# A change to a kernel

A Trainium2 kernel in Tile. Each change is traced through the code before it is run; then its result is given, and at the end why.

## The inputs

From the reference program:

~~~python
D_MODEL = 1024
BATCH = 1
SEQ = 512
DEPTH = 2
HEAD_DIM = 64
N_HEADS_TOTAL = D_MODEL // HEAD_DIM
N_HEADS_A = N_HEADS_TOTAL // 4
N_HEADS_B = N_HEADS_TOTAL // 4
N_HEADS_C = N_HEADS_TOTAL // 2
N_KV_C = N_HEADS_C // 4
N_IDX_HEADS = 4
IDX_DIM = HEAD_DIM
TOPK_MAX = 256
WINDOW = 128
BLOCK = 128
ROPE_THETA = 10000.0
NORM_EPS = 1e-6
MIX_WIDTH = N_HEADS_TOTAL * HEAD_DIM
D_FF = -(-8 * D_MODEL // (3 * 256)) * 256
_COLS = (N_HEADS_A * HEAD_DIM, HEAD_DIM, HEAD_DIM,
         N_IDX_HEADS * IDX_DIM, IDX_DIM, N_IDX_HEADS,
         N_HEADS_B * HEAD_DIM, N_HEADS_B * HEAD_DIM, N_HEADS_B * HEAD_DIM,
         N_HEADS_C * HEAD_DIM, N_KV_C * HEAD_DIM, N_KV_C * HEAD_DIM)
IN_COLS = sum(_COLS)
CHUNK = 64
Q_BLOCK = 128
RMS_EPS = 1e-6
SUBLN_EPS = 1e-5
D_MIX = D_MODEL
D_FF_2 = 4 * D_MODEL
DA_WIDTH = D_MIX // 4
DA_V = 64
DA_HEADS = DA_WIDTH // DA_V
DA_QK = DA_V // 2
MLA_WIDTH = D_MIX // 4
MLA_V = 64
MLA_HEADS = MLA_WIDTH // MLA_V
MLA_NOPE = 64
def setup_inputs(seed=0):
    out = dict(first_inputs(seed))
    for name, value in second_inputs(seed + 1).items():
        if name != "x":
            out[name + "_2"] = value
    return out
def setup_inputs(seed=0):
    import zlib
    import numpy as np
    out = dict(_drawn_inputs(seed))
    spreads = {}
    factors = {'ln1': 3.907,
     'ln2': 6.288,
     'qn_a': 8.0,
     'kn_a': 8.0,
     'qn_c': 8.0,
     'kn_c': 8.0,
     'sinks': 22.199,
     'g_out': 5.52,
     'norm_g_2': 16.191,
     'diff_lambda_2': 8.0,
     'diff_subln_g_2': 200.0,
     'mla_q_norm_g_2': 64.0,
     'mla_kv_norm_g_2': 60.127,
     'conv_b_2': 60.176,
     'ssm_norm_g_2': 64.0,
     'b_ada_2': 3.57,
     'a_log_2': 2.69,
     'd_skip_2': 64.0}
    for name, (base, spread) in spreads.items():
        noise = np.random.default_rng([zlib.crc32(name.encode()), seed]).standard_normal(out[name].shape)
        drawn = base * np.exp(spread * noise) if base else spread * noise
        out[name] = jnp.asarray(drawn.astype(out[name].dtype))
    for name, factor in factors.items():
        out[name] = (out[name] * factor).astype(out[name].dtype)
    return out
~~~

## The kernel

This version passes the check below. Parts that the changes do not touch are left out, as marked.

~~~python
import math
from contextlib import ExitStack
import numpy as np
import concourse.bass as bass
import concourse.tile as tile
from concourse import mybir
from concourse._compat import with_exitstack
F32 = mybir.dt.float32
F32R = mybir.dt.float32r
BF16 = mybir.dt.bfloat16
I32 = mybir.dt.int32
AF = mybir.ActivationFunctionType
ALU = mybir.AluOpType
AX = mybir.AxisListType
P = 128
D = 1024
S = 512
NB = 4
KT = 8
DEPTH = 2
FF1 = 2816
FF2 = 4096
NF1 = FF1 // P
NF2 = FF2 // P
NSEL = 128
BIG = 1.0e30
EPS = 1e-6
A_CHUNKS = (("idx", 324), ("dsa", 384), ("sbv", 512), ("sbqk", 512), ("swq", 512))
B_CHUNKS = (("mla", 424), ("aqk", 512), ("vz", 384), ("zz", 384))
CHUNK1 = 8
CHUNK2 = 8
def _col_layout():
    names = []
    for l in range(DEPTH):
        names += [(f"ln1_{l}", 8), (f"ln2_{l}", 8), (f"bmod_{l}", 48), (f"gout_{l}", 8)]
    for l in range(DEPTH):
        names += [(f"bada_{l}", 48)] + [(f"ng{i}_{l}", 8) for i in range(4)]
        names += [(f"qng_{l}", 2), (f"kvng_{l}", 1), (f"woutg_{l}", 8), (f"convw_{l}", 24), (f"convb_{l}", 6)]
    off, o = {}, 0
    for n, w in names:
        off[n] = (o, w)
        o += w
    return off, o
def _row_layout():
    names = []
    for l in range(DEPTH):
        names += [(f"qna_{l}", 64), (f"kna_{l}", 64), (f"qnc_{l}", 64), (f"knc_{l}", 64), (f"sinks_{l}", 8)]
    for l in range(DEPTH):
        names += [(f"lam_{l}", 128), (f"dtb_{l}", 8), (f"alog_{l}", 8), (f"dskip_{l}", 8)]
    off, o = {}, 0
    for n, w in names:
        off[n] = (o, w)
        o += w
    return off, o
COLS, NCOLS = _col_layout()
ROWS, NROWS = _row_layout()
CONST_W = {"ident": 128, "cm": 512, "swm": 256, "sbm": 128, "tgt": 128, "tle": 128, "cosd": 256, "sins": 256,
           "invf": 16}
def _const_offsets():
    off, o = {}, 0
    for n, w in CONST_W.items():
        off[n] = (o, w)
        o += w
    return off, o
COFF, NCONST = _const_offsets()
# ... lines 66 to 68 left out
    def put(n, a):
        o, w = COFF[n]
        c[:, o:o + w] = a
    put("ident", np.eye(P, dtype=np.float32))
    cm = np.zeros((P, 512), np.float32)
    cm[:, 384:] = np.where(q[None, :] <= q[:, None], 0.0, -BIG)
    put("cm", cm)
    k2 = np.arange(2 * P)
    diff = q[:, None] + P - k2[None, :]
    put("swm", np.where((diff >= 0) & (diff < P), 0.0, -BIG))
    put("sbm", np.where(q[None, :] < q[:, None], 0.0, -BIG))
    put("tgt", (q[:, None] > q[None, :]).astype(np.float32))
    put("tle", (q[:, None] <= q[None, :]).astype(np.float32))
    inv = (1.0 / (np.float32(10000.0) ** (np.arange(0, 64, 2, dtype=np.float32) / np.float32(64)))).astype(np.float32)
    ang = (np.arange(S, dtype=np.float32)[:, None] * inv[None, :]).astype(np.float32)
    cos = np.cos(ang.astype(np.float64)).astype(np.float32).reshape(NB, P, 32)
    sin = np.sin(ang.astype(np.float64)).astype(np.float32).reshape(NB, P, 32)
    put("cosd", np.concatenate([cos, cos], -1).transpose(1, 0, 2).reshape(P, 256))
    put("sins", np.concatenate([-sin, sin], -1).transpose(1, 0, 2).reshape(P, 256))
    inv2 = (1.0 / (np.float32(10000.0) ** (np.arange(0, 32, 2, dtype=np.float32) / np.float32(32)))).astype(np.float32)
    put("invf", np.broadcast_to(inv2, (P, 16)))
    return c
class Net:
    def __init__(self, ctx, tc, io):
        self.tc, self.nc, self.io = tc, tc.nc, io
        ep = ctx.enter_context
        self.cp = ep(tc.tile_pool(name="const", bufs=1))
        self.xp = ep(tc.tile_pool(name="xres", bufs=1))
        self.hp = ep(tc.tile_pool(name="hT", bufs=2))
        self.wp = ep(tc.tile_pool(name="w", bufs=4))
        self.mp = ep(tc.tile_pool(name="mod", bufs=2))
        self.gp = ep(tc.tile_pool(name="grow", bufs=2))
        self.p4 = ep(tc.tile_pool(name="s4", bufs=9))
        self.p2 = ep(tc.tile_pool(name="s2", bufs=17))
        self.sm = ep(tc.tile_pool(name="small", bufs=16))
        self.ps = ep(tc.tile_pool(name="ps", bufs=6, space=bass.MemoryType.PSUM))
        self.po = ep(tc.tile_pool(name="po", bufs=2, space=bass.MemoryType.PSUM))
        self.dp = ep(tc.tile_pool(name="dr", bufs=2, space=bass.MemoryType.DRAM))
        self.uid = 0
        self.bgq = []
        self.setup()
    def nm(self, s):
        self.uid += 1
        return f"{s}_{self.uid}"
    def t4(self, shape=(P, 1024), dt=F32, name="t4"):
        return self.p4.tile(list(shape), dt, tag="s4", name=self.nm(name))
    def t2(self, shape=(P, 512), dt=F32, name="t2"):
        return self.p2.tile(list(shape), dt, tag="s2", name=self.nm(name))
    def tiny(self, shape, dt=F32, name="sm"):
        return self.sm.tile(list(shape), dt, tag="sm", name=self.nm(name))
    def bank(self, name="ps"):
        return self.ps.tile([P, 512], F32, tag="ps", name=self.nm(name))
    def obank(self, name="po"):
        return self.po.tile([P, 512], F32, tag="po", name=self.nm(name))
    def col(self, name):
        o, w = COLS[name]
        return self.cols[:, o:o + w]
    def row(self, name):
        o, w = ROWS[name]
        return self.rows[:, o:o + w]
    def const(self, name):
        o, w = COFF[name]
        return self.consts[:, o:o + w]
    def mm3(self, out, lh, ll, rh, rl, start, stop):
        mm = self.nc.tensor.matmul
        mm(out, lh, rh, start=start, stop=False)
        mm(out, lh, rl, start=False, stop=False)
        mm(out, ll, rh, start=False, stop=stop)
    def power(self, out, in_, p):
        n = in_.shape[-1]
        ex = {-0.5: self.exm}[p]
        self.nc.gpsimd.tensor_tensor(out, in_, ex[:, :n], op=ALU.pow)
    def setup(self):
        nc, io = self.nc, self.io
        self.x = [self.xp.tile([P, D], F32, name=f"x{t}") for t in range(NB)]
        for t in range(NB):
            nc.sync.dma_start(self.x[t], io["x"][t * P:(t + 1) * P, :])
        self.cols = self.cp.tile([P, NCOLS], F32, name="cols")
        nc.sync.dma_start(self.cols, io["cols"])
        self.consts = self.cp.tile([P, NCONST], F32, name="consts")
        nc.sync.dma_start(self.consts, io["consts"])
        self.rows = self.cp.tile([P, NROWS], F32, name="rows")
        r = io["rows"]
        nc.sync.dma_start(self.rows, bass.AP(tensor=r.tensor, offset=r.offset, ap=[[0, P], [1, NROWS]]))
        self.ident = self.const("ident")
        self.identb = self.cp.tile([P, P], BF16, name="identb")
        nc.vector.tensor_copy(self.identb, self.ident)
        self.sbmb = self.cp.tile([P, 4 * P], BF16, name="sbmb")
        nc.vector.tensor_copy(self.sbmb.rearrange("p (h n) -> p h n", n=P),
                              self.const("sbm")[:, None, :].to_broadcast([P, 4, P]))
        self.exm = self.cp.tile([P, 16], F32, name="exm")
        nc.vector.memset(self.exm, -0.5)
        self.modscr = self.cp.tile([P, D], F32, name="modscr")
        self.csil = {}
    def cond(self, blk):
        if blk in self.csil:
            return self.csil[blk]
        nc = self.nc
        c = self.io["c" if blk == 0 else "c2"]
        t = self.cp.tile([P, D], F32, tag="csil", name=self.nm("csil"))
        nc.sync.dma_start(t, bass.AP(tensor=c.tensor, offset=c.offset, ap=[[0, P], [1, D]]))
        nc.scalar.activation(t, t, AF.Silu)
        self.csil[blk] = t
        return t
    def mod_tile(self, lay, f):
        nc = self.nc
        blk = lay // DEPTH
        cs = self.cond(blk)
        m = self.mods[lay]
        w = self.mp.tile([P, D], F32, tag="modw", name=self.nm("modw"))
        nc.sync.dma_start(w, self.io["wmod"][lay, f])
        nc.vector.scalar_tensor_tensor(self.modscr, w, 1.0, cs, op0=ALU.mult, op1=ALU.mult, accum_out=m[:, f:f + 1])
    def mod_group(self, lay, g):
        nc = self.nc
        m = self.mods[lay]
        blk, l = divmod(lay, DEPTH)
        b = self.col(("bmod_%d" if blk == 0 else "bada_%d") % l)[:, g * 8:g * 8 + 8]
        mg = m[:, g * 8:g * 8 + 8]
        nc.vector.tensor_add(mg, mg, b)
        if g in (1, 4):
            gn = {(0, 1): "ln1_%d", (0, 4): "ln2_%d", (1, 1): "ng0_%d", (1, 4): "ng2_%d"}[blk, g] % l
            nc.vector.scalar_tensor_tensor(mg, mg, 1.0, self.col(gn), op0=ALU.add, op1=ALU.mult)
        elif g in (2, 5) and blk == 1:
            nc.vector.tensor_mul(mg, mg, self.col(("ng1_%d" if g == 2 else "ng3_%d") % l))
    def mod_list(self, lay, groups):
        out = []
        for g in groups:
            for i in range(8):
                out.append(lambda f=g * 8 + i: self.mod_tile(lay, f))
                if i == 7:
                    f0 = out.pop()
                    out.append(lambda f0=f0, g=g: (f0(), self.mod_group(lay, g)))
        return out
    def new_mods(self, lay):
        self.mods[lay] = self.cp.tile([P, 48], F32, tag=f"mods{lay % 2}", name=self.nm("mods"))
    def bg(self, n):
        for _ in range(n):
            if self.bgq:
                self.bgq.pop(0)()
    def gate_row(self, lay, g):
        nc = self.nc
        pt = self.bank("gr")
        nc.tensor.transpose(pt[:8, :P], self.mods[lay][:, g * 8:g * 8 + 8], self.ident)
        s = self.t2(name="gr")[:8, :P]
        nc.vector.tensor_copy(s, pt[:8, :P])
        d = self.dp.tile([8, P], F32, tag="gd", name=self.nm("gd"))
        nc.sync.dma_start(d, s)
        r = self.gp.tile([P, D], F32, tag="grow", name=self.nm("grow"))
        nc.sync.dma_start(r, bass.AP(tensor=d.tensor, offset=d.offset, ap=[[0, P], [1, D]]))
        return r
    def unit(self, src, n, gains=None, prio=600):
        nc = self.nc
        with self.tc.high_priority(offset=prio):
            raw = self.wp.tile([P, 1024], F32, tag="raw", name=self.nm("raw"))
            nc.sync.dma_start(raw[:, :n], src[:, :n])
            hi = self.wp.tile([P, 1024], F32R, tag="whi", name=self.nm("whi"))
            lo = self.wp.tile([P, 1024], F32R, tag="wlo", name=self.nm("wlo"))
            if gains is None:
                nc.scalar.copy(hi[:, :n], raw[:, :n])
                nc.vector.tensor_sub(lo[:, :n], raw[:, :n], hi[:, :n].bitcast(F32))
            else:
                w = n // len(gains)
                for i, g in enumerate(gains):
                    a = slice(i * w, (i + 1) * w)
                    nc.scalar.activation(hi[:, a], raw[:, a], AF.Copy, scale=g)
                    nc.vector.scalar_tensor_tensor(lo[:, a], raw[:, a], g, hi[:, a].bitcast(F32),
                                                   op0=ALU.mult, op1=ALU.subtract)
        return hi, lo
    def hl(self):
        h = self.hp.tile([P, NB, KT, P], F32R, tag="hT", name=self.nm("hThi"))
        l = self.hp.tile([P, NB, KT, P], F32R, tag="hT", name=self.nm("hTlo"))
        return h, l
    def norm_T(self, lay, ga, gb):
# ... lines 242 to 244 left out
        for t in range(NB):
            xs = self.t4(name="xs")
            ss = self.tiny([P, 1])
            nc.scalar.activation(xs, self.x[t], AF.Square, accum_out=ss)
            r = self.tiny([P, 1])
            nc.gpsimd.tensor_scalar(r, ss, 1.0 / D, EPS, op0=ALU.mult, op1=ALU.add)
            self.power(r, r, -0.5)
            nc.vector.tensor_scalar_mul(xs, self.x[t], r)
            for h in range(2):
# ... lines 254 to 258 left out
                for k in range(4):
                    kk = h * 4 + k
                    a = m[:, ga * 8 + kk:ga * 8 + kk + 1]
                    b = m[:, gb * 8 + kk:gb * 8 + kk + 1]
                    sl = slice(k * P, (k + 1) * P)
                    if k % 2 == 0:
                        nc.vector.tensor_scalar(v[:, sl], pt[:, sl], a, b, op0=ALU.mult, op1=ALU.add)
                    else:
                        nc.scalar.activation(v[:, sl], pt[:, sl], AF.Identity, scale=a, bias=b)
                hs = hh[:, t, h * 4:h * 4 + 4, :].rearrange("p k n -> p (k n)")
                ls = hlo[:, t, h * 4:h * 4 + 4, :].rearrange("p k n -> p (k n)")
# ... lines 270 to 272 left out
    def proj(self, src, base, ncols, hT, consume, gains=None, bg=0):
        ps = [self.bank("pj") for _ in range(NB)]
        hh, hlo = hT
        for u in range(4):
            wh, wl = self.unit(src[base + u], 2 * ncols, gains=gains and gains[2 * u:2 * u + 2])
            for t in range(NB):
                for i in range(2):
                    k = 2 * u + i
                    self.mm3(ps[t][:, :ncols], hh[:, t, k, :], hlo[:, t, k, :], wh[:, i * ncols:(i + 1) * ncols],
                             wl[:, i * ncols:(i + 1) * ncols], k == 0, k == KT - 1)
            self.bg(bg)
        for t in range(NB):
            consume(t, ps[t])
    def rope(self, src, nh, C, Sn, half, out, eng=None):
        nc = self.nc
        w = 2 * half
        t1 = self.t2(name="rp1")[:, :nh * w].rearrange("p (h d) -> p h d", d=w)
        t2 = self.t2(name="rp2")[:, :nh * w].rearrange("p (h d) -> p h d", d=w)
        nc.vector.tensor_tensor(t1, src, C[:, None, :].to_broadcast([P, nh, w]), op=ALU.mult)
        nc.vector.tensor_tensor(t2[:, :, :half], src[:, :, half:], Sn[:, None, :half].to_broadcast([P, nh, half]),
                                op=ALU.mult)
        nc.vector.tensor_tensor(t2[:, :, half:], src[:, :, :half], Sn[:, None, half:].to_broadcast([P, nh, half]),
                                op=ALU.mult)
        (eng or nc.vector).tensor_tensor(out, t1, t2, op=ALU.add)
    def rstd(self, src, nh, w, out, eps=EPS):
        nc = self.nc
        sq = self.t2(name="sq")
        nc.scalar.activation(sq[:, :nh * w], src, AF.Square)
        nc.vector.tensor_reduce(out, sq[:, :nh * w].rearrange("p (h d) -> p h d", d=w), axis=AX.X, op=ALU.add)
        nc.gpsimd.tensor_scalar(out, out, 1.0 / w, eps, op0=ALU.mult, op1=ALU.add)
        self.power(out, out, -0.5)
    def transposes(self, pairs, bank):
        for i, ap in enumerate(pairs):
            self.nc.tensor.transpose(bank[:, i * P:(i + 1) * P], ap, self.ident)
    def finish(self, o, t, c0, yT, nh=4, sums=None, eps=EPS, gain=1.0, norm=True):
# ... lines 308 to 332 left out
    def put_yT(self, y, n, t, c0, yT):
        nc = self.nc
        yh, yl = yT
        pt = self.bank("yt")
        nk = n // P
        self.transposes([y[:, i * P:(i + 1) * P] for i in range(nk)], pt)
        k0 = c0 // P
        hs = yh[:, t, k0:k0 + nk, :].rearrange("p k n -> p (k n)")
        ls = yl[:, t, k0:k0 + nk, :].rearrange("p k n -> p (k n)")
        nc.scalar.copy(hs, pt[:, :n])
        nc.vector.tensor_sub(ls, pt[:, :n], hs.bitcast(F32))
    def b1_attention(self, lay, hT):
        nc, tc, io = self.nc, self.tc, self.io
# ... lines 346 to 348 left out
        def gained(gname):
            g = self.row(gname)
            tt = self.t2(name="gt")
            Ct = tt[:, 0:256].rearrange("p (t d) -> p t d", d=64)
            St = tt[:, 256:512].rearrange("p (t d) -> p t d", d=64)
            nc.gpsimd.tensor_tensor(Ct, cosd, g[:, None, :].to_broadcast([P, NB, 64]), op=ALU.mult)
            nc.gpsimd.tensor_tensor(St[:, :, :32], sins[:, :, :32], g[:, None, 32:].to_broadcast([P, NB, 32]),
                                    op=ALU.mult)
            nc.gpsimd.tensor_tensor(St[:, :, 32:], sins[:, :, 32:], g[:, None, :32].to_broadcast([P, NB, 32]),
                                    op=ALU.mult)
            return Ct, St
        W = io["win1"]
# ... lines 361 to 364 left out
        def take_idx(t, ps):
            r = self.t2(name="ri")
            src = ps[:, :320].rearrange("p (h d) -> p h d", d=64)
            self.rope(src, 5, cosd[:, t, :], sins[:, t, :], 32, r[:, :320].rearrange("p (h d) -> p h d", d=64))
            nc.vector.tensor_copy(r[:, 320:384], r[:, 256:320])
            nc.vector.tensor_copy(wi[:, t, :], ps[:, 320:324])
            pt = self.bank("it")
            self.transposes([r[:, 0:128], r[:, 128:256], r[:, 256:384]], pt)
            nc.scalar.copy(qiT[:, :, t * P:(t + 1) * P], pt[:, :256].rearrange("p (a n) -> p a n", a=2))
            nc.scalar.copy(kiT[:, t * P:(t + 1) * P], pt[:, 256:384])
# ... lines 375 to 412 left out
        def take_sbqk(t, ps):
            q = self.t2(name="qb")
            nc.scalar.copy(q, ps)
            pt = self.bank("bt")
            self.transposes([q[:, i * P:(i + 1) * P] for i in range(4)], pt)
            nc.scalar.activation(qbT[:, :, t * P:(t + 1) * P], pt[:, :256].rearrange("p (a n) -> p a n", a=2),
                                 AF.Copy, scale=0.125)
            nc.vector.tensor_copy(kbT[:, :, t * P:(t + 1) * P], pt[:, 256:].rearrange("p (a n) -> p a n", a=2))
# ... lines 421 to 424 left out
        def take_swq(t, ps):
            self.rstd(ps, 8, 64, scC[:, t, :])
            nc.gpsimd.tensor_scalar(scC[:, t, :], scC[:, t, :], 0.125, 0.0, op0=ALU.mult, op1=ALU.add)
            q = self.t2(name="qc")
            self.rope(ps.rearrange("p (h d) -> p h d", d=64), 8, Cqc[:, t, :], Sqc[:, t, :], 32,
                      q.rearrange("p (h d) -> p h d", d=64))
            pt = self.bank("ct")
            self.transposes([q[:, i * P:(i + 1) * P] for i in range(4)], pt)
            for i in range(2):
                nc.scalar.copy(qcT[i][:, :, t * P:(t + 1) * P],
                               pt[:, i * 256:(i + 1) * 256].rearrange("p (a n) -> p a n", a=2))
        self.proj(W, base + 16, 512, hT, take_swq, bg=2 if lay == 0 else 0)
        qaT = self.t4((P, 2, S), name="qaT")
        kaT = self.t2((P, S), name="kaT")
        va = self.t2((P, NB, 64), name="va")
        scA = self.tiny([P, NB, 4], name="scA")
        Cqa, Sqa = gained(f"qna_{l}")
        Cka, Ska = gained(f"kna_{l}")
        def take_dsa(t, ps):
            nc.scalar.copy(va[:, t, :], ps[:, 320:384])
            rs = self.tiny([P, 5])
            self.rstd(ps[:, :320], 5, 64, rs)
            nc.gpsimd.tensor_scalar(scA[:, t, :], rs[:, :4], 0.125, 0.0, op0=ALU.mult, op1=ALU.add)
            r = self.t2(name="ra")
            self.rope(ps[:, :256].rearrange("p (h d) -> p h d", d=64), 4, Cqa[:, t, :], Sqa[:, t, :], 32,
                      r[:, :256].rearrange("p (h d) -> p h d", d=64))
            self.rope(ps[:, 256:320].rearrange("p (h d) -> p h d", d=64), 1, Cka[:, t, :], Ska[:, t, :], 32,
                      r[:, 256:320].rearrange("p (h d) -> p h d", d=64))
            nc.vector.tensor_scalar_mul(r[:, 320:384], r[:, 256:320], rs[:, 4:5])
            nc.vector.tensor_scalar_mul(r[:, 256:320], r[:, 256:320], rs[:, 4:5])
            pt = self.bank("at")
            self.transposes([r[:, 0:128], r[:, 128:256], r[:, 256:384]], pt)
            nc.scalar.copy(qaT[:, :, t * P:(t + 1) * P], pt[:, :256].rearrange("p (a n) -> p a n", a=2))
            nc.scalar.copy(kaT[:, t * P:(t + 1) * P], pt[:, 256:384])
        self.proj(W, base + 4, 384, hT, take_dsa, bg=2 if lay == 0 else 0)
        yT = self.hl()
        nc.scalar.preload_act_table_set("natural_log_exp_and_others")
        for t in range(1, NB):
            nk = (t + 1) * P
            s = sc[t]
            m8 = self.tiny([P, 8])
            for _ in range(NSEL // 8):
                nc.vector.max(m8, s[:, :nk])
                nc.vector.match_replace(s[:, :nk], m8, s[:, :nk], -3.0e38)
            nc.vector.tensor_scalar(s[:, :nk], s[:, :nk], -2.0e38, -BIG, op0=ALU.is_gt, op1=ALU.mult)
        for t in range(NB):
            nk = (t + 1) * P
            hb = 2 if t < 2 else 1
            o = self.obank("ob")
            for heads in ([(0, 2), (1, 3)] if hb == 2 else [(0,), (1,), (2,), (3,)]):
                b = self.bank("z")
                nc.tensor.matmul(b[:, :hb * nk].rearrange("p (h n) -> p h n", n=nk)[:, :, nk - P:], self.identb,
                                 self.sbmb[:, :hb * P].rearrange("p (h n) -> p h n", n=P), start=True, stop=True)
                for i, h in enumerate(heads):
                    p0 = 64 * (h % 2)
                    c0 = i * nk
                    nc.tensor.matmul(b[:, c0:c0 + nk], qbT[p0:p0 + 64, h // 2, t * P:(t + 1) * P],
                                     kbT[p0:p0 + 64, h // 2, :nk], start=False, stop=True, skip_group_check=True)
                n = hb * nk
                e = self.t2(name="e")
                nc.scalar.activation(e[:, :n], b[:, :n], AF.Abs)
                nc.scalar.activation(e[:, :n], e[:, :n], AF.Exp, scale=-1.0)
                nc.scalar.activation(e[:, :n], e[:, :n], AF.Ln, bias=1.0)
                rl = self.t2(name="rz")
                nc.scalar.activation(rl[:, :n], b[:, :n], AF.Relu)
                C = self.t2(name="C")
                for i in range(hb):
                    sl = slice(i * nk, (i + 1) * nk)
                    nc.vector.tensor_tensor_scan(C[:, sl][:, ::-1], rl[:, sl][:, ::-1], e[:, sl][:, ::-1], 0.0,
                                                 ALU.add, ALU.add)
                nc.vector.tensor_tensor(C[:, :n], b[:, :n], C[:, :n], op=ALU.subtract)
                nc.scalar.activation(e[:, :n], C[:, :n], AF.Exp)
                self.pv(e, heads, t + 1, lambda h, j: vb[:, j, h * 64:(h + 1) * 64], o)
            self.finish(o[:, :256], t, 256, yT)
        swm = self.const("swm")
        sinks = self.row(f"sinks_{l}")
        for t in range(NB):
# ... lines 502 to 505 left out
            for g in range(2):
# ... lines 507 to 509 left out
                for hh in range(2):
                    b = self.bank("sw")
                    p0 = 64 * hh
                    for i in range(2):
                        nc.tensor.matmul(b[:, i * nk:(i + 1) * nk], qcT[g][p0:p0 + 64, i, t * P:(t + 1) * P],
                                         kcT[p0:p0 + 64, g, k0:k0 + nk], start=True, stop=True)
                    s = self.t2(name="sm")
                    for i in range(2):
                        h = 2 * i + hh
# ... lines 519 to 530 left out
                for hh in range(2):
                    for i in range(2):
                        h = 2 * i + hh
                        sl = slice(i * nk, (i + 1) * nk)
                        nc.scalar.activation(sms[hh][:, sl], sms[hh][:, sl], AF.Exp, scale=scl[:, h:h + 1],
                                             bias=nb_[:, h:h + 1], accum_out=sums[:, h:h + 1])
                    self.pv(sms[hh], (hh, hh + 2), nb,
                            lambda h, j: vc[:, (t - 1 + j) if t else 0, g * 64:(g + 1) * 64], o)
                nc.vector.tensor_add(sums, sums, es)
                self.finish(o[:, :256], t, 512 + 256 * g, yT, sums=sums)
        for t in range(NB):
# ... lines 542 to 547 left out
            for h in range(4):
# ... lines 549 to 557 left out
                nc.scalar.activation(s[:, :nk], s[:, :nk], AF.Exp, scale=scA[:, t, h:h + 1], bias=nb_[:, h:h + 1],
                                     accum_out=sums[:, h:h + 1])
                self.pv(s, (h,), t + 1, lambda h, j: va[:, j, :], o)
            self.finish(o[:, :256], t, 0, yT, sums=sums)
        return yT
    def pv(self, p, heads, nblk, v, o):
        nc = self.nc
        n = len(heads) * nblk
        pt = self.bank("pT")
        self.transposes([p[:, i * P:(i + 1) * P] for i in range(n)], pt)
# ... lines 568 to 570 left out
        else:
            nc.vector.tensor_copy(s[:, :n * P], pt[:, :n * P])
        for i, h in enumerate(heads):
            for j in range(nblk):
                a = (i * nblk + j) * P
                nc.tensor.matmul(o[:, h * 64:(h + 1) * 64], s[:, a:a + P], v(h, j), start=j == 0,
                                 stop=j == nblk - 1)
    def residual_gate(self, lay, t, n, ps, grow, last):
        nc = self.nc
        tmp = self.t2(name="rg")
        sl = slice(n * 512, (n + 1) * 512)
        nc.vector.tensor_tensor(tmp, ps, grow[:, sl], op=ALU.mult)
        (nc.vector if last else nc.gpsimd).tensor_tensor(self.x[t][:, sl], self.x[t][:, sl], tmp, op=ALU.add)
    def b1_layer(self, lay):
        nc, io = self.nc, self.io
        l = lay
        hT = self.norm_T(lay, 1, 0)
        yT = self.b1_attention(lay, hT)
        while lay == 0 and self.bgq:
            self.bg(1)
        g1 = self.gate_row(lay, 2)
        gout = self.col(f"gout_{l}")
        gains = [gout[:, k:k + 1] for k in range(KT)]
        for n in range(2):
            self.proj(io["wo1"], l * 8 + n * 4, 512, yT,
                      lambda t, ps, n=n: self.residual_gate(lay, t, n, ps, g1, True), gains=gains)
        hT = self.norm_T(lay, 4, 3)
        g2 = self.gate_row(lay, 5)
        self.new_mods(lay + 1)
        self.bgq = self.mod_list(lay + 1, [1, 0, 2, 4, 3, 5])
        chunks = [(a, min(a + CHUNK1, NF1)) for a in range(0, NF1, CHUNK1)]
        for ci, (a, b) in enumerate(chunks):
            gT = []
            for f in range(a, b):
                gp, up = self.bank("g"), self.bank("u")
                for j, ps in enumerate((gp, up)):
                    wh, wl = self.unit(io["wgu1"][l, f, j], 1024)
                    self.ff_mm(ps, wh, wl, hT)
                s = self.t2(name="silu")
                nc.scalar.activation(s, gp, AF.Silu)
                nc.vector.tensor_tensor(s, s, up, op=ALU.mult)
                gT.append(self.split_g(s))
                self.bg(2)
            self.down(io["wd1"], l, a, gT,
                      lambda t, n, ps, last=ci == len(chunks) - 1: self.residual_gate(lay, t, n, ps, g2, last))
        while self.bgq:
            self.bg(1)
    def ff_mm(self, ps, wh, wl, hT):
        hh, hlo = hT
        for k in range(KT):
            sl = slice(k * P, (k + 1) * P)
            self.mm3(ps.rearrange("p (t n) -> p t n", t=NB), wh[:, sl], wl[:, sl], hh[:, :, k, :], hlo[:, :, k, :],
                     k == 0, k == KT - 1)
    def split_g(self, s):
        nc = self.nc
        gh = self.t2(dt=F32R, name="gh")
        gl = self.t2(dt=F32R, name="gl")
        nc.scalar.copy(gh, s)
        nc.vector.tensor_sub(gl, s, gh.bitcast(F32))
        return gh, gl
    def down(self, w, l, a, gT, consume):
        nf = len(gT)
        for n in range(2):
            ps = [self.bank("dn") for _ in range(NB)]
            for u in range(0, nf, 2):
                wh, wl = self.unit(w[l, n, (a + u) // 2], 1024)
                for t in range(NB):
                    for i in range(2):
                        gh, gl = gT[u + i]
                        ts = slice(t * P, (t + 1) * P)
                        ws = slice(i * 512, (i + 1) * 512)
                        self.mm3(ps[t], gh[:, ts], gl[:, ts], wh[:, ws], wl[:, ws], u + i == 0, u + i == nf - 1)
            for t in range(NB):
                consume(t, n, ps[t])
    def b2_setup(self):
        nc, cp = self.nc, self.cp
        pi = self.t2((P, NB), I32, name="pos")
        nc.sync.dma_start(pi, self.io["pos"])
# ... lines 649 to 666 left out
        r = self.t2((P, NB, 16), name="ra")
        nc.vector.tensor_scalar(r, ang, lim, -lim, op0=ALU.min, op1=ALU.max)
        self.C2 = cp.tile([P, NB, 32], F32, name="C2")
        self.S2 = cp.tile([P, NB, 32], F32, name="S2")
# ... lines 671 to 673 left out
        nc.vector.scalar_tensor_tensor(r, ang, math.pi / 2, k, op0=ALU.add, op1=ALU.add)
        nc.vector.tensor_scalar(r, r, lim, -lim, op0=ALU.min, op1=ALU.max)
        nc.scalar.activation(self.C2[:, :, :16], r, AF.Sin)
        nc.scalar.copy(self.C2[:, :, 16:], self.C2[:, :, :16])
        self.mrow = cp.tile([P, P], BF16, name="mrow")
        self.mcol = cp.tile([P, 64], BF16, name="mcol")
# ... lines 680 to 682 left out
        self.ones = cp.tile([P, 64], F32, name="ones")
        nc.vector.memset(self.ones, 1.0)
    def softmax_exp(self, b, hb, nk, scale, sums, cols, e):
        nc = self.nc
        mx = self.tiny([P, hb])
        nc.vector.tensor_reduce(mx, b[:, :hb * nk].rearrange("p (h n) -> p h n", n=nk), axis=AX.X, op=ALU.max)
        nc.vector.tensor_scalar_mul(mx, mx, -scale)
        for i in range(hb):
            sl = slice(i * nk, (i + 1) * nk)
            nc.scalar.activation(e[:, sl], b[:, sl], AF.Exp, scale=scale, bias=mx[:, i:i + 1],
                                 accum_out=sums[:, cols[i]:cols[i] + 1])
    def b2_mixer(self, lay, hT):
        nc, io = self.nc, self.io
        l = lay - DEPTH
        W = io["win2"]
# ... lines 698 to 709 left out
        def take_mla(t, ps):
# ... lines 711 to 715 left out
            ss = self.tiny([P, 2])
            nc.scalar.activation(cn[:, :256], ps[:, :256], AF.Square, accum_out=ss[:, 0:1])
            nc.scalar.activation(cn[:, 256:384], ps[:, 256:384], AF.Square, accum_out=ss[:, 1:2])
            nc.gpsimd.tensor_scalar(ss[:, 0:1], ss[:, 0:1], 1.0 / 256, EPS, op0=ALU.mult, op1=ALU.add)
            nc.gpsimd.tensor_scalar(ss[:, 1:2], ss[:, 1:2], 1.0 / 128, EPS, op0=ALU.mult, op1=ALU.add)
# ... lines 721 to 729 left out
            self.transposes([cn[:, i * P:(i + 1) * P] for i in range(3)], pt)
            ch, cl = self.t2(dt=F32R, name="ch"), self.t2(dt=F32R, name="cl")
            nc.scalar.copy(ch[:, :384], pt[:, :384])
            nc.vector.tensor_sub(cl[:, :384], pt[:, :384], ch[:, :384].bitcast(F32))
            qp, kp = self.bank("uq"), self.bank("ukv")
            (qh, ql), (vh, vl) = latw["q"], latw["kv"]
            for k in range(2):
                sl, ws = slice(k * P, (k + 1) * P), slice(k * 384, (k + 1) * 384)
                self.mm3(qp[:, :384], ch[:, sl], cl[:, sl], qh[:, ws], ql[:, ws], k == 0, k == 1)
            self.mm3(kp, ch[:, 256:384], cl[:, 256:384], vh[:, :512], vl[:, :512], True, True)
            qc = self.t2(name="qc")[:, :384].rearrange("p (h d) -> p h d", d=96)
# ... lines 741 to 756 left out
        def take_z(t, ps):
            zs[t] = self.t2(name="zs")
            nc.scalar.activation(zs[t], ps, AF.Silu)
# ... lines 760 to 770 left out
                                               op0=ALU.mult, op1=ALU.add)
            nc.scalar.activation(y, y, AF.Silu, bias=cb[:, c:c + 1])
            xc.append(y)
        bmT, cmT = xc[4], xc[5]
        xt = {}
        btok = self.t2((P, NB, P), name="btok")
        for t in range(NB):
            ts = slice(t * P, (t + 1) * P)
            pt = self.bank("xt")
            self.transposes([xc[c][:, ts] for c in range(4)], pt)
            xt[t] = self.t2(name="xt")
            nc.scalar.copy(xt[t], pt)
        pt = self.bank("bt")
        self.transposes([bmT[:, t * P:(t + 1) * P] for t in range(NB)], pt)
        nc.vector.tensor_copy(btok, pt.rearrange("p (t n) -> p t n", t=NB))
        qdT = self.t4((P, 2, S), name="qdT")
        kdT = self.t4((P, 2, S), name="kdT")
        vd = self.t4((P, NB, 256), name="vd")
        def take_aqk(t, ps):
            q = self.t2(name="aq")
            nc.scalar.copy(q, ps)
            pt = self.bank("aT")
            self.transposes([q[:, i * P:(i + 1) * P] for i in range(4)], pt)
            nc.scalar.copy(qdT[:, :, t * P:(t + 1) * P], pt[:, :256].rearrange("p (a n) -> p a n", a=2))
            nc.vector.tensor_copy(kdT[:, :, t * P:(t + 1) * P], pt[:, 256:].rearrange("p (a n) -> p a n", a=2))
        self.proj(W, base + 8, 512, hT, take_aqk)
        self.proj(W, base + 12, 256, hT, lambda t, ps: nc.scalar.copy(vd[:, t, :], ps[:, :256]))
        yT = self.hl()
        nc.scalar.preload_act_table_set("natural_log_exp_and_others")
        dt = self.tiny([P, NB, 8], name="dt")
        sg = self.tiny([P, NB, 8], name="dtx")
        nc.scalar.activation(sg, dtr, AF.Abs)
        nc.scalar.activation(sg, sg, AF.Exp, scale=-1.0)
        nc.scalar.activation(sg, sg, AF.Ln, bias=1.0)
        nc.vector.scalar_tensor_tensor(dt, dtr, 0.0, sg, op0=ALU.max, op1=ALU.add)
        na = self.tiny([P, 8], name="na")
        nc.scalar.activation(na, self.row(f"alog_{l}"), AF.Exp)
        dtA = self.tiny([P, NB, 8], name="dtA")
        nc.vector.scalar_tensor_tensor(dtA, dt, -1.0, na[:, None, :].to_broadcast([P, NB, 8]), op0=ALU.mult,
                                       op1=ALU.mult)
        tgt, tle = self.const("tgt"), self.const("tle")
        dsk = self.row(f"dskip_{l}")
        st = None
        for t in range(NB):
            ts = slice(t * P, (t + 1) * P)
            pe = self.bank("cs")
            nc.tensor.matmul(pe[:, 0:8], tle, dtA[:, t, :], start=True, stop=True)
            nc.tensor.matmul(pe[:, 8:16], tgt, dtA[:, t, :], start=True, stop=True)
            nc.tensor.matmul(pe[:64, 16:20], self.ones, dtA[:, t, 0:4], start=True, stop=True)
            nc.tensor.matmul(pe[64:, 16:20], self.ones, dtA[:, t, 4:8], start=True, stop=True)
            ex = self.tiny([P, 20], name="ex")
            nc.scalar.activation(ex, pe[:, :20], AF.Exp)
            xd = self.t2(name="xd")
            xt3 = xt[t].rearrange("p (h d) -> p h d", d=64)
            xd3 = xd.rearrange("p (h d) -> p h d", d=64)
            nc.vector.tensor_tensor(xd3, xt3, dt[:, t, :, None].to_broadcast([P, 8, 64]), op=ALU.mult)
            yd = self.obank("yd")
            yo = [self.bank("yo"), self.bank("yo")] if t else None
# ... lines 829 to 880 left out
            for g in range(2):
                nc.scalar.activation(jk[:, :256], y[:, g * 256:g * 256 + 256], AF.Square, accum_out=ss[:, g:g + 1])
            nc.gpsimd.tensor_scalar(ss, ss, 1.0 / 256, EPS, op0=ALU.mult, op1=ALU.add)
            self.power(ss, ss, -0.5)
# ... lines 885 to 887 left out
        for t in range(NB):
# ... lines 889 to 892 left out
            for h0 in range(0, 4, hb):
                b = self.bank("ms")
                heads = list(range(h0, h0 + hb))
                nc.tensor.matmul(b[:, :hb * nk].rearrange("p (h n) -> p h n", n=nk)[:, :, nk - 64:],
                                 self.mrow[0:1, :], self.mcol[0:1, None, :].to_broadcast([1, hb, 64]), start=True,
                                 stop=True)
                for i, h in enumerate(heads):
                    nc.tensor.matmul(b[:, i * nk:(i + 1) * nk], qmT[h // 2][:96, h % 2, t * P:(t + 1) * P],
                                     kmT[h // 2][:96, h % 2, :nk], start=False, stop=True, skip_group_check=True)
                e = self.t2(name="em")
                self.softmax_exp(b, hb, nk, 96.0 ** -0.5, sums, heads, e)
                self.pv(e, heads, t + 1, lambda h, j: vm[:, j, h * 64:(h + 1) * 64], o)
            self.finish(o[:, :256], t, 256, yT, sums=sums, norm=False)
        lp = self.row(f"lam_{l}")
        lam = self.tiny([P, 2], name="lam")
        lj = self.tiny([P, 32], name="lj")
        for i in range(2):
            nc.vector.scalar_tensor_tensor(lj, lp[:, 64 * i:64 * i + 32], 1.0, lp[:, 64 * i + 32:64 * i + 64],
                                           op0=ALU.mult, op1=ALU.mult, accum_out=lam[:, i:i + 1])
        nc.scalar.activation(lam, lam, AF.Exp)
        nlam = self.tiny([P, 1], name="nlam")
        nc.vector.scalar_tensor_tensor(nlam, lam[:, 1:2], -li, lam[:, 0:1], op0=ALU.add, op1=ALU.subtract)
        for t in range(NB):
# ... lines 916 to 918 left out
            for h in range(4):
# ... lines 920 to 935 left out
                nc.vector.scalar_tensor_tensor(es[0][:, :nk], es[1][:, :nk], c, es[0][:, :nk], op0=ALU.mult,
                                               op1=ALU.add)
                self.pv(es[0], (h,), t + 1, lambda h, j: vd[:, j, h * 64:(h + 1) * 64], o)
            self.finish(o[:, :256], t, 0, yT, sums=sums[:, :4], eps=1e-5, gain=1.0 - li)
        return yT
    def post(self, t, y, grow):
        nc = self.nc
        ss = self.tiny([P, 1])
        jk = self.t4(name="jk")
        nc.scalar.activation(jk, y, AF.Square, accum_out=ss)
        nc.gpsimd.tensor_scalar(ss, ss, 1.0 / D, EPS, op0=ALU.mult, op1=ALU.add)
        self.power(ss, ss, -0.5)
        nc.vector.scalar_tensor_tensor(y, y, ss, grow, op0=ALU.mult, op1=ALU.mult)
        nc.vector.tensor_add(self.x[t], self.x[t], y)
    def b2_layer(self, lay):
        nc, io = self.nc, self.io
        l = lay - DEPTH
        if lay == DEPTH:
            self.b2_setup()
        hT = self.norm_T(lay, 1, 0)
        yT = self.b2_mixer(lay, hT)
        g1 = self.gate_row(lay, 2)
        wg = self.col(f"woutg_{l}")
        gains = [wg[:, k:k + 1] for k in range(KT)]
        yb = [None] * NB
        def take_out(t, ps, n):
            if n == 0:
                yb[t] = self.t4(name="yb")
            nc.scalar.copy(yb[t][:, n * 512:(n + 1) * 512], ps)
            if n == 1:
                self.post(t, yb[t], g1)
        for n in range(2):
            self.proj(io["wo2"], l * 8 + n * 4, 512, yT, lambda t, ps, n=n: take_out(t, ps, n), gains=gains)
        hT = self.norm_T(lay, 4, 3)
        g2 = self.gate_row(lay, 5)
        if lay + 1 < 2 * DEPTH:
            self.new_mods(lay + 1)
            self.bgq = self.mod_list(lay + 1, [1, 0, 2, 4, 3, 5])
        ya = [None] * NB
        nch = NF2 // CHUNK2
        def take_down(t, n, ps, ci):
            sl = slice(n * 512, (n + 1) * 512)
            if ci == 0:
                if n == 0:
                    ya[t] = self.t4(name="ya")
                nc.scalar.copy(ya[t][:, sl], ps)
            else:
                nc.vector.tensor_add(ya[t][:, sl], ya[t][:, sl], ps)
            if ci == nch - 1 and n == 1:
                self.post(t, ya[t], g2)
        for ci in range(nch):
            gT = []
            for f in range(ci * CHUNK2, (ci + 1) * CHUNK2):
                up = self.bank("u")
                wh, wl = self.unit(io["wu2"][l, f], 1024)
                self.ff_mm(up, wh, wl, hT)
                s = self.t2(name="rl")
                nc.scalar.activation(s, up, AF.Relu)
                nc.vector.tensor_mul(s, s, s)
                gT.append(self.split_g(s))
                self.bg(2)
            self.down(io["wd2"], l, ci * CHUNK2, gT, lambda t, n, ps, ci=ci: take_down(t, n, ps, ci))
        while self.bgq:
            self.bg(1)
    def run(self, nlayers=4):
        nc = self.nc
        self.mods = {}
        self.new_mods(0)
        for f in self.mod_list(0, [1, 0]):
            f()
        self.bgq = self.mod_list(0, [2, 4, 3, 5])
        for lay in range(nlayers):
            if lay < 2:
                self.b1_layer(lay)
            else:
                self.b2_layer(lay)
        for t in range(NB):
            nc.sync.dma_start(self.io["out"][t * P:(t + 1) * P, :], self.x[t])
@with_exitstack
def net_kernel(ctx: ExitStack, tc: tile.TileContext, io, nlayers=4):
    Net(ctx, tc, io).run(nlayers)
def _units_cols(w, sizes, kk=2):
    out = []
    for c0, nc_ in sizes:
        blk = w[:, c0:c0 + nc_].reshape(KT // kk, kk, P, nc_).transpose(0, 2, 1, 3).reshape(KT // kk, P, kk * nc_)
        out.append(blk)
    return out
def _prep(inp):
    f = np.float32
    g = {k: np.asarray(v) for k, v in inp.items()}
# ... lines 1026 to 1032 left out
    def putc(n, a):
        o, w = COLS[n]
        cols[:, o:o + w] = a
    def pc(v):
        return np.asarray(v).reshape(-1, P).T
    rows = np.zeros((1, NROWS), f)
    def putr(n, a):
        o, w = ROWS[n]
        rows[0, o:o + w] = np.asarray(a).reshape(-1)
# ... lines 1042 to 1071 left out
    def pad_units(units):
        out = np.zeros((len(units), P, 1024), f)
        for i, u in enumerate(units):
            out[i, :, :u.shape[1]] = u
        return out
    units = []
    for l in range(DEPTH):
# ... lines 1079 to 1081 left out
        for parts in ((qi, ki, wi), (qa, ka, va), (vb, kc, vc), (qb, kb), (qc,)):
            cc = np.concatenate(parts, 1)
            units += list(_units_cols(cc, [(0, cc.shape[1])])[0])
    arr["win1"] = pad_units(units)
    def halves(w):
        k = w.shape[0] // P
        return w.reshape(k // 2, 2, P, 2, 512).transpose(3, 0, 2, 1, 4).reshape(2, k // 2, P, 1024)
    arr["wo1"] = np.concatenate([halves(g["w_o"][l]).reshape(8, P, 1024) for l in range(DEPTH)])
    arr["wd1"] = np.stack([halves(g["w_down"][l]) for l in range(DEPTH)])
    def ftiles(w):
        n = w.shape[1] // P
        return w.reshape(KT, P, n, P).transpose(2, 1, 0, 3).reshape(n, P, 1024)
    u2 = []
    for l in range(DEPTH):
        w = g["w_in_2"][l]
        aq, ak, av, cq, ckv, kr, z, xbc, dt = np.split(
            w, np.cumsum([256, 256, 256, 256, 128, 32, 512, 768])[:8], axis=1)
        for parts in ((cq, ckv, kr, dt), (z,), (aq, ak), (av,)):
            cc = np.concatenate(parts, 1)
            u2 += list(_units_cols(cc, [(0, cc.shape[1])])[0])
    arr["win2"] = pad_units(u2)
    arr["wxbc"] = np.stack([ftiles(g["w_in_2"][l][:, 1696:2464]) for l in range(DEPTH)])
# ... lines 1104 to 1107 left out
    arr["wu2"] = np.stack([ftiles(g["w_up_2"][l]) for l in range(DEPTH)])
    arr["wd2"] = np.stack([halves(g["w_down_2"][l]) for l in range(DEPTH)])
    arr["wgu1"] = np.stack([np.stack([ftiles(g["w_gate"][l]), ftiles(g["w_up"][l])], 1) for l in range(DEPTH)])
    return arr
def _build(arrays, nlayers=4):
    import concourse.bacc as _bacc
    nc = _bacc.Bacc("TRN2", target_bir_lowering=False, num_devices=1)
    io = {}
    for n, a in arrays.items():
        io[n] = nc.dram_tensor(f"in_{n}_dram", a.shape, mybir.dt.from_np(a.dtype), kind="ExternalInput").ap()
    io["out"] = nc.dram_tensor("out_0_dram", (S, D), F32, kind="ExternalOutput").ap()
    with tile.TileContext(nc) as tc:
        net_kernel(tc, io, nlayers)
    return nc
def kernel(**inputs):
    from concourse.bass_utils import run_bass_kernel_spmd as _run
    arrays = _prep(inputs)
    nc = _build(arrays)
    r = _run(nc, [{f"in_{n}_dram": a for n, a in arrays.items()}], core_ids=[0])
    return r.results[0]["out_0_dram"].reshape(1, S, D)
~~~

## The check

Each version is built for the chip and then run in the instruction-level simulator with its race detector on. The run must end, and the outputs must be finite and agree with the reference within bounds. A version can fail by a data race, a semaphore race, a deadlock, NaN or inf, wrong values, a read of memory that it has not written, or a refusal by the build. The simulator fills memory that was never written with NaN and refuses most reads of bytes that still belong to an earlier tile. Tile gives a tile its slot at its first write; tiles of one tag take their slots in the order in which the code first writes them, while other ready work may be reordered; a deadlock over slots is found when the kernel is built. The race detector takes semaphore waits and drains, with what follows from them, as order. Queue order serves between TensorE's matmuls and transposes, except in the row-tile case below; on another engine it does not order a compute instruction's write after an earlier compute instruction's read, whatever the distance. It also counts as data races, when nothing orders them, two engines on one PSUM bank and 32-partition quadrant, reads included; two matmuls from different row tiles of one tiling mode into one bank and quadrant; and two Pool instructions in which different Q7 cores both read or both write the same 16 partitions, the cores being counted from each operand's start partition. A wait on an engine's compute instruction covers its earlier compute instructions. Most reads of SBUF or PSUM bytes last written under another tensor's name are refused, padding included.

## Change 1, to the kernel above

~~~diff
--- before.py
+++ after.py
@@ -27,8 +27,8 @@
 EPS = 1e-6
 A_CHUNKS = (("idx", 324), ("dsa", 384), ("sbv", 512), ("sbqk", 512), ("swq", 512))
 B_CHUNKS = (("mla", 424), ("aqk", 512), ("vz", 384), ("zz", 384))
-CHUNK1 = 8
-CHUNK2 = 8
+CHUNKS1 = ((0, 6), (6, 12), (12, 18), (18, 22))
+CHUNKS2 = ((0, 6), (6, 12), (12, 18), (18, 24), (24, 28), (28, 32))
 def _col_layout():
     names = []
     for l in range(DEPTH):
@@ -99,8 +99,9 @@
         self.mp = ep(tc.tile_pool(name="mod", bufs=2))
         self.gp = ep(tc.tile_pool(name="grow", bufs=2))
         self.p4 = ep(tc.tile_pool(name="s4", bufs=9))
-        self.p2 = ep(tc.tile_pool(name="s2", bufs=17))
-        self.sm = ep(tc.tile_pool(name="small", bufs=16))
+        self.p2 = ep(tc.tile_pool(name="s2", bufs=18))
+        self.sm = ep(tc.tile_pool(name="small", bufs=64))
+        self.sl = ep(tc.tile_pool(name="smallw", bufs=8))
         self.ps = ep(tc.tile_pool(name="ps", bufs=6, space=bass.MemoryType.PSUM))
         self.po = ep(tc.tile_pool(name="po", bufs=2, space=bass.MemoryType.PSUM))
         self.dp = ep(tc.tile_pool(name="dr", bufs=2, space=bass.MemoryType.DRAM))
@@ -115,7 +116,11 @@
     def t2(self, shape=(P, 512), dt=F32, name="t2"):
         return self.p2.tile(list(shape), dt, tag="s2", name=self.nm(name))
     def tiny(self, shape, dt=F32, name="sm"):
+        if int(np.prod(shape[1:])) > 8:
+            return self.sl.tile(list(shape), dt, tag="sl", name=self.nm(name))
         return self.sm.tile(list(shape), dt, tag="sm", name=self.nm(name))
+    def act_set(self, name):
+        self.tc.keep_in_program_order(self.nc.scalar.preload_act_table_set(name))
     def bank(self, name="ps"):
         return self.ps.tile([P, 512], F32, tag="ps", name=self.nm(name))
     def obank(self, name="po"):
@@ -158,7 +163,6 @@
                               self.const("sbm")[:, None, :].to_broadcast([P, 4, P]))
         self.exm = self.cp.tile([P, 16], F32, name="exm")
         nc.vector.memset(self.exm, -0.5)
-        self.modscr = self.cp.tile([P, D], F32, name="modscr")
         self.csil = {}
     def cond(self, blk):
         if blk in self.csil:
@@ -177,7 +181,7 @@
         m = self.mods[lay]
         w = self.mp.tile([P, D], F32, tag="modw", name=self.nm("modw"))
         nc.sync.dma_start(w, self.io["wmod"][lay, f])
-        nc.vector.scalar_tensor_tensor(self.modscr, w, 1.0, cs, op0=ALU.mult, op1=ALU.mult, accum_out=m[:, f:f + 1])
+        nc.vector.scalar_tensor_tensor(w, w, 1.0, cs, op0=ALU.mult, op1=ALU.mult, accum_out=m[:, f:f + 1])
     def mod_group(self, lay, g):
         nc = self.nc
         m = self.mods[lay]
@@ -458,7 +462,7 @@
             nc.scalar.copy(kaT[:, t * P:(t + 1) * P], pt[:, 256:384])
         self.proj(W, base + 4, 384, hT, take_dsa, bg=2 if lay == 0 else 0)
         yT = self.hl()
-        nc.scalar.preload_act_table_set("natural_log_exp_and_others")
+        self.act_set("natural_log_exp_and_others")
         for t in range(1, NB):
             nk = (t + 1) * P
             s = sc[t]
@@ -598,8 +602,7 @@
         g2 = self.gate_row(lay, 5)
         self.new_mods(lay + 1)
         self.bgq = self.mod_list(lay + 1, [1, 0, 2, 4, 3, 5])
-        chunks = [(a, min(a + CHUNK1, NF1)) for a in range(0, NF1, CHUNK1)]
-        for ci, (a, b) in enumerate(chunks):
+        for ci, (a, b) in enumerate(CHUNKS1):
             gT = []
             for f in range(a, b):
                 gp, up = self.bank("g"), self.bank("u")
@@ -612,7 +615,7 @@
                 gT.append(self.split_g(s))
                 self.bg(2)
             self.down(io["wd1"], l, a, gT,
-                      lambda t, n, ps, last=ci == len(chunks) - 1: self.residual_gate(lay, t, n, ps, g2, last))
+                      lambda t, n, ps, last=ci == len(CHUNKS1) - 1: self.residual_gate(lay, t, n, ps, g2, last))
         while self.bgq:
             self.bg(1)
     def ff_mm(self, ps, wh, wl, hT):
@@ -796,7 +799,7 @@
         self.proj(W, base + 8, 512, hT, take_aqk)
         self.proj(W, base + 12, 256, hT, lambda t, ps: nc.scalar.copy(vd[:, t, :], ps[:, :256]))
         yT = self.hl()
-        nc.scalar.preload_act_table_set("natural_log_exp_and_others")
+        self.act_set("natural_log_exp_and_others")
         dt = self.tiny([P, NB, 8], name="dt")
         sg = self.tiny([P, NB, 8], name="dtx")
         nc.scalar.activation(sg, dtr, AF.Abs)
@@ -972,7 +975,7 @@
             self.new_mods(lay + 1)
             self.bgq = self.mod_list(lay + 1, [1, 0, 2, 4, 3, 5])
         ya = [None] * NB
-        nch = NF2 // CHUNK2
+        nch = len(CHUNKS2)
         def take_down(t, n, ps, ci):
             sl = slice(n * 512, (n + 1) * 512)
             if ci == 0:
@@ -983,9 +986,9 @@
                 nc.vector.tensor_add(ya[t][:, sl], ya[t][:, sl], ps)
             if ci == nch - 1 and n == 1:
                 self.post(t, ya[t], g2)
-        for ci in range(nch):
+        for ci, (a, b) in enumerate(CHUNKS2):
             gT = []
-            for f in range(ci * CHUNK2, (ci + 1) * CHUNK2):
+            for f in range(a, b):
                 up = self.bank("u")
                 wh, wl = self.unit(io["wu2"][l, f], 1024)
                 self.ff_mm(up, wh, wl, hT)
@@ -994,7 +997,7 @@
                 nc.vector.tensor_mul(s, s, s)
                 gT.append(self.split_g(s))
                 self.bg(2)
-            self.down(io["wd2"], l, ci * CHUNK2, gT, lambda t, n, ps, ci=ci: take_down(t, n, ps, ci))
+            self.down(io["wd2"], l, a, gT, lambda t, n, ps, ci=ci: take_down(t, n, ps, ci))
         while self.bgq:
             self.bg(1)
     def run(self, nlayers=4):
~~~

### Trace

1. Hunks in order.
- `CHUNK1`/`CHUNK2` become the tuples `CHUNKS1` and `CHUNKS2`.
- Tag `s2` goes from 17 to 18 slots and `sm` from 16 to 64. A new pool `smallw` (tag `sl`) has 8 slots.
- `tiny` sends shapes with more than 8 elements per partition to `sl`. `act_set` wraps the table preload in `tc.keep_in_program_order`.
- `modscr` (4096 B) goes. `mod_tile` now writes its product over `w` (tag `modw`).
- Both preloads call `act_set`.
- The `b1_layer` loop, its `last` test, `nch`, the `b2_layer` loop and the `down` call use the new tuples.

2. Chunk bounds, block 1. The trips are (0,6), (6,12), (12,18), (18,22), and `NF1` = 2816/128 = 22, so each f from 0 to 21 occurs once. In `down`, nf = 6, 6, 6, 4, and `range(0, nf, 2)` with `gT[u + i]` reaches at most nf-1. The weight index `(a + u) // 2` gives 0,1,2, then 3,4,5, then 6,7,8, then 9,10. That is 11 units with none skipped, since every a is even. `start` is set at u+i == 0 and `stop` at nf-1, per chunk and per bank, so each group opens with its own start.

3. Chunk bounds, block 2. The trips end at 6, 12, 18, 24, 28, 32, and `NF2` = 32. The units are 0-2, 3-5, 6-8, 9-11, 12-13, 14-15, which makes 16. `nch` = 6. `take_down` copies at ci 0, adds at ci 1 to 5, and calls `post` at ci 5 with n 1. The default `ci=ci` binds per trip. In block 1, `last` is bound at lambda creation and is true at ci = 3 only. Every chunk is added into `x[t]` once; `last` only selects the engine.

4. Does a removed name survive? The printed uses of `CHUNK1`, `CHUNK2` and `modscr` are all rewritten. The new attributes `self.sl` and `self.act_set` collide with no printed method; the many `sl` names are locals.

5. Background work. `self.bg(2)` runs per f, so block 1 pops 44 of 48 entries and the `while self.bgq` loop drains the other 4. Block 2 has 64 pops available for 48 entries. The f count is unchanged, so `mods[lay+1]` is complete before the next `norm_T`.

6. `s2` pressure. A chunk of 6 holds 12 tiles from `split_g`, plus one `silu` and the `rg` temporaries in `down`. The old chunk held 16 of 17; the new one holds 12 of 18. The last chunk of 4 holds 8. Next-chunk tiles can take free slots while `down` of the prior chunk runs, and first writes follow code order, so they cannot overtake tiles that `down` itself needs first. Attention code sees one more slot and no more tiles.

7. SBUF sum, per partition, in bytes.
- Const: cols 386×4 = 1544 (1568 padded to 32), consts 1808×4 = 7232, rows 832×4 = 3328, identb 256, sbmb 1024, exm 64, csil 4096, two mods 384, C2 and S2 1024, mrow 256, mcol 128, ones 256. That gives 19616 without `modscr`.
- xres 16384; hT 2×16384 = 32768; w 3×4×4096 = 49152; mod 8192; grow 8192; s4 36864.
- s2 18×2048 = 36864; sm 64×32 = 2048; sl 8×128 = 1024.
- The total is 211104 against about 208 KiB usable by the Trainium skill's SBUF page. The old total is 212128: `modscr` returns 4096, s2 takes 2048, sl takes 1024, and sm stays at 2048 (16×128 before). Any const tile left out counts equally on both sides, so the new version is 1024 B smaller.

8. Does each `sm` tile fit its 32 B slot? The test `int(np.prod(shape[1:])) > 8` leaves at most 8 fp32 there. `m8` [P,8] is exactly 32 B, `rs` [P,5] is 20 B and `sums` is small. Wider ones such as `scA` (16), `dt`, `dtx`, `dtA`, `lj` (32) and `ex` (20) go to `sl`, whose slot is 128 B.

9. Can 8 `sl` slots deadlock? In block 1, `scA` is live to the end of attention. `scC` and `wi` are allocated in left-out lines and may be two more, making about 3. In block 2 there are `dtr` (left out, possibly tiny), `dt`, `sg`, `dtA`, then one `ex` per t. `sg` and `dtr` die at the `dt` instruction, leaving `dt` and `dtA` long-lived plus rotating `ex`. After the scan only `lj` appears. Even with a couple unseen, that stays under 8. The `sm` side receives a subset of the former tiles with four times the slots, so it cannot be tighter.

10. `mod_tile` in place. `dma_start(w, ...)` writes w on SP. The vector op reads `w` and `cs` and writes `w` with the same pattern. Does overlap corrupt? The skill's Vector page warns about partial overlap when port 1 runs half-way ahead in a 2-port mode. This op has two SBUF tensor inputs, so both ports are taken, and the output address equals the input address element for element. Each element is read before it is replaced. `accum_out` goes to `m[:, f:f+1]`, a different tile. Both inputs start at partition 0, so there is no quadrant mismatch. Nobody reads `w` afterwards.

11. Reuse of `modw`. With two slots, the DMA for f+2 writes a slot last read and written by the vector op of f. Tile tracks that write as well as the read and emits the wait for the DMA queue. Dropping `modscr` only removes a write-after-write chain between vector ops; no other wait depended on it.

12. `act_set`. The preload touches no tile, bank or slot. Could pinning its position close a cycle? Instructions before it in code do not need results of later ones. First writes of each tag already follow code order, and slots freed for earlier tiles are freed by earlier readers. The written order is a feasible schedule, so no cycle arises. Whether `keep_in_program_order` accepts the preload's return value is not shown by any printed line and the Trainium skill does not say. The call gives no printed contradiction.

13. PSUM: banks stay 6 + 2 = 8. `down` takes 4 `dn` banks as before and the f loop two. No engine or quadrant pairing changes. Pool operations on `sm` tiles still start at partition 0, so each Q7 core keeps its own partitions.

14. Weighing. No certain fault is found. The riskiest new access is the in-place write in `mod_tile`, closed by identical patterns and two SBUF inputs in `scalar_tensor_tensor(w, w, 1.0, cs, ...)`. Remaining doubts are the unseen `sl` tiles against 8 slots (deadlock) and the ordering call (build). The forecast is that the version passes.

Verdict before the run: it passes the check (chance of passing: 86 in 100).

### Result

The version passed the check.

## Why change 1 passed

A near version deadlocked:

~~~text
DeadlockException: Deadlock detected!
Tile gl_812_3767 (needed by I-3769, InstTensorTensor from kernel.py::634) is waiting for a slot of tag 's2' of pool 's2' (bufs=16); all of that tag's slots are held by gh_720_3239, gh_733_3314, gh_746_3389, gh_759_3464, gh_772_3541, gh_785_3616, gh_798_3691, gh_811_3766, gl_721_3240, gl_734_3315, gl_747_3390, gl_760_3465, gl_773_3542, gl_786_3617, gl_799_3692, silu_810_3763.
Tile whi_849_4009 (needed by I-4011, InstTensorCopy from kernel.py::232) is waiting for a slot of tag 'whi' of pool 'w' (bufs=4); all of that tag's slots are held by whi_829_3873, whi_840_3919, whi_843_3949, whi_846_3979.
[cut]
~~~

From that version to this one (the hunks that bear on the fault; 3 others are left out):

~~~diff
--- before.py
+++ after.py
@@ -28,6 +28,6 @@
 A_CHUNKS = (("idx", 324), ("dsa", 384), ("sbv", 512), ("sbqk", 512), ("swq", 512))
 B_CHUNKS = (("mla", 424), ("aqk", 512), ("vz", 384), ("zz", 384))
-CHUNK1 = 8
-CHUNK2 = 8
+CHUNKS1 = ((0, 6), (6, 12), (12, 18), (18, 22))
+CHUNKS2 = ((0, 6), (6, 12), (12, 18), (18, 24), (24, 28), (28, 32))
 def _col_layout():
     names = []
@@ -100,5 +100,5 @@
         self.gp = ep(tc.tile_pool(name="grow", bufs=2))
         self.p4 = ep(tc.tile_pool(name="s4", bufs=9))
-        self.p2 = ep(tc.tile_pool(name="s2", bufs=16))
+        self.p2 = ep(tc.tile_pool(name="s2", bufs=18))
         self.sm = ep(tc.tile_pool(name="small", bufs=64))
         self.sl = ep(tc.tile_pool(name="smallw", bufs=8))
@@ -164,5 +164,4 @@
         self.exm = self.cp.tile([P, 16], F32, name="exm")
         nc.vector.memset(self.exm, -0.5)
-        self.modscr = self.cp.tile([P, D], F32, name="modscr")
         self.csil = {}
     def cond(self, blk):
@@ -183,5 +182,5 @@
         w = self.mp.tile([P, D], F32, tag="modw", name=self.nm("modw"))
         nc.sync.dma_start(w, self.io["wmod"][lay, f])
-        nc.vector.scalar_tensor_tensor(self.modscr, w, 1.0, cs, op0=ALU.mult, op1=ALU.mult, accum_out=m[:, f:f + 1])
+        nc.vector.scalar_tensor_tensor(w, w, 1.0, cs, op0=ALU.mult, op1=ALU.mult, accum_out=m[:, f:f + 1])
     def mod_group(self, lay, g):
         nc = self.nc
@@ -604,6 +603,5 @@
         self.new_mods(lay + 1)
         self.bgq = self.mod_list(lay + 1, [1, 0, 2, 4, 3, 5])
-        chunks = [(a, min(a + CHUNK1, NF1)) for a in range(0, NF1, CHUNK1)]
-        for ci, (a, b) in enumerate(chunks):
+        for ci, (a, b) in enumerate(CHUNKS1):
             gT = []
             for f in range(a, b):
@@ -989,7 +987,7 @@
             if ci == nch - 1 and n == 1:
                 self.post(t, ya[t], g2)
-        for ci in range(nch):
+        for ci, (a, b) in enumerate(CHUNKS2):
             gT = []
-            for f in range(ci * CHUNK2, (ci + 1) * CHUNK2):
+            for f in range(a, b):
                 up = self.bank("u")
                 wh, wl = self.unit(io["wu2"][l, f], 1024)
~~~

The place that the message names is tag `s2` in the feed-forward loop. Each f puts a `gh` and a `gl` from `split_g` into `gT`. `self.down(...)`, which reads them, comes only after the loop over f. The tile `s` must also stay until `nc.vector.tensor_sub(gl, s, gh.bitcast(F32))` has read it.

With eight f per chunk the last trip needs 8 `gh`, 8 `gl` and 1 `silu`, which is 17 slots. The near version had `bufs=16`. Its message lists 8 `gh`, 7 `gl` and `silu_810` as holders, with `gl_812` waiting. That subtraction would release `silu_810` but needs the slot itself, so the cycle is closed. The `whi` line is likely a follow-on.

`CHUNKS1` and `CHUNKS2` cap a chunk at six f, so the peak of this loop is 12 + 1 = 13 of 18. In `down`, 12 tiles plus the `rg` temporaries also fit. The kernel before the change escaped with exactly 17 of 17.

Writing the product over `w` removes `modscr`, whose 4096 B equal the two extra `s2` slots. By the trace's sum, 18 slots with `modscr` kept would be 215200 B against about 208 KiB (not run). The slot rule comes from the check's text and the message; the counts come from the code.

On a chip. No chip run of this version is shown, and a pass in the simulator leaves that open.

The trace in hindsight. The forecast was right. Step 6 decided it: twelve `split_g` tiles plus one `silu` against 18 slots. It left out that the old peak, with `silu`, was 17 of 17. Step 14 ranked the in-place write as riskiest, though the near run points to `s2`.

In step 13, "the f loop two" holds only for `b1_layer`, which takes two banks per f (`g`, `u`); it is false for `b2_layer`, which takes one (`u`). The 211104 B and 212128 B of step 7 recount correctly.

Step 9 guessed at `scC`, `wi` and `dtr`, which rest on left-out lines. The pass settles that 8 `sl` slots suffice, that `keep_in_program_order` accepts the preload's return value, and that the pinned preload closes no cycle.

To carry over. When a chunk length or a `bufs` count changes, count the tiles of that tag kept until the chunk's consumer runs, add the temporary still being read on the last trip, and compare that peak with the slots.
